# A change to a kernel

A Trainium2 kernel in raw Bass. Each change is traced through the code before it is run; then its result is given, and at the end why.

## The inputs

From the reference program:

~~~python
D_MODEL = 2048
BATCH = 1
SEQ = 256
DEPTH = 2
GRID_W = 64
EPS = 1e-6
ATT_HEADS = 8
ATT_KV_HEADS = 2
ATT_HEAD_DIM = D_MODEL // 16
ROPE_THETA = 10000.0
Q_BLOCK = 128
ML_HEADS = 4
ML_HEAD_DIM = D_MODEL // 8
ML_CHUNK = 128
CONV_W = 5
POOL_WINDOWS = (2, 4, 8, 16)
POOL_GROUPS = 4
POOL_DIM = D_MODEL // POOL_GROUPS
PEER_HEADS = 8
PEER_NKEYS = 128
PEER_EXPERTS = PEER_NKEYS * PEER_NKEYS
PEER_TOPK = 16
PEER_DKEY = 256
PEER_BLOCK = 128
N_EVEN = (DEPTH + 1) // 2
N_ODD = DEPTH // 2
ATT_Q = ATT_HEADS * ATT_HEAD_DIM
ATT_KV = ATT_KV_HEADS * ATT_HEAD_DIM
ML_W = ML_HEADS * ML_HEAD_DIM
N_GATE_COLS = 4 * ML_HEADS
MIX_W = ATT_Q + ML_W
IN_SPLITS = [ATT_Q, ATT_Q + ATT_KV, ATT_Q + 2 * ATT_KV, ATT_Q + 2 * ATT_KV + 2 * ML_W,
             ATT_Q + 2 * ATT_KV + 3 * ML_W, ATT_Q + 2 * ATT_KV + 4 * ML_W]
IN_WIDTH = ATT_Q + 2 * ATT_KV + 4 * ML_W + N_GATE_COLS
kernel_name = 'hybrid_gqa_mlstm_pool_peer_encoder'
_drawn_inputs = setup_inputs
def setup_inputs(seed: int = 0) -> dict:
    key = jax.random.key(seed)
    ks = jax.random.split(key, 20)
    f32 = jnp.float32
    nrm = lambda k, shape, scale: jax.random.normal(k, shape, f32) * scale
    gain = lambda k, shape: 1.0 + 0.02 * jax.random.normal(k, shape, f32)
    f_bias = jnp.linspace(3.0, 6.0, ML_HEADS, dtype=f32)
    zeros_h = jnp.zeros((ML_HEADS,), f32)
    gate_base = jnp.concatenate([zeros_h, f_bias, zeros_h, f_bias])
    return {
        'x': nrm(ks[0], (BATCH, SEQ, D_MODEL), 1.0),
        'norm_mix_g': gain(ks[1], (DEPTH, D_MODEL)),
        'norm_ffn_g': gain(ks[2], (DEPTH, D_MODEL)),
        'w_in': nrm(ks[3], (N_EVEN, D_MODEL, IN_WIDTH), D_MODEL ** -0.5),
        'b_gate': gate_base[None, :] + nrm(ks[4], (N_EVEN, N_GATE_COLS), 0.1),
        'conv_w': nrm(ks[5], (N_EVEN, CONV_W, 2 * ML_W), CONV_W ** -0.5),
        'q_gain': gain(ks[6], (N_EVEN, ATT_HEAD_DIM)),
        'k_gain': gain(ks[7], (N_EVEN, ATT_HEAD_DIM)),
        'ml_gain': gain(ks[8], (N_EVEN, ML_W)),
        'w_out': nrm(ks[9], (N_EVEN, MIX_W, D_MODEL), MIX_W ** -0.5),
        'pool_w': nrm(ks[10], (N_ODD, POOL_GROUPS, POOL_DIM, POOL_DIM), POOL_DIM ** -0.5),
        'layer_scale': gain(ks[11], (N_ODD, D_MODEL)),
        'peer_wq': nrm(ks[12], (DEPTH, D_MODEL, PEER_HEADS * PEER_DKEY), D_MODEL ** -0.5),
        'peer_keys': nrm(ks[13], (DEPTH, PEER_HEADS, 2, PEER_NKEYS, PEER_DKEY // 2), (PEER_DKEY // 2) ** -0.5),
        'peer_u': nrm(ks[14], (DEPTH, PEER_EXPERTS, D_MODEL), D_MODEL ** -0.5),
        'peer_v': nrm(ks[15], (DEPTH, PEER_EXPERTS, D_MODEL), PEER_HEADS ** -0.5),
        'norm_f': gain(ks[16], (D_MODEL,)),
    }
def setup_inputs(seed=0):
    import zlib
    import numpy as np
    out = dict(_drawn_inputs(seed))
    spreads = {}
    factors = {'q_gain': 4.66,
     'k_gain': 4.803,
     'layer_scale': 26.133,
     'norm_f': 24.415,
     'ml_gain': 10.47,
     'norm_ffn_g': 2.932}
    for name, (base, spread) in spreads.items():
        noise = np.random.default_rng([zlib.crc32(name.encode()), seed]).standard_normal(out[name].shape)
        drawn = base * np.exp(spread * noise) if base else spread * noise
        out[name] = __import__('jax').numpy.asarray(drawn.astype(out[name].dtype))
    for name, factor in factors.items():
        out[name] = (out[name] * factor).astype(out[name].dtype)
    return out
~~~

## The kernel

This version passes the check below. Parts that the changes do not touch are left out, as marked.

~~~python
import math
from contextlib import ExitStack
import concourse.bass as bass
from concourse import mybir
fp32 = mybir.dt.float32
u32 = mybir.dt.uint32
ALU = mybir.AluOpType
ACT = mybir.ActivationFunctionType
X = mybir.AxisListType.X
P = 128
D = 2048
TB = 2
S = TB * P
KC = D // P
LAYERS = 2
EPS = 1e-6
AH, AKV, AD = 8, 2, 128
# ... lines 18 to 20 left out
PH, PK, NK = 8, 16, 128
EXPERTS = NK * NK
NEG = -3.0e38
BANK = 512
R_AK = 0
# ... lines 26 to 34 left out
NO = D // BANK
MC = MD // P
HALF = KC // 2
WR = 3
UT0, UT1, UP = 6, 7, 3
VD, VG = 1024, D - 1024
VH = VD // 2
VR, DR = 8, 4
POOLW = (2, 4, 8, 16)
HK = PH * PK
BAND = (0, P - max(POOLW) // 2)
LAST_T0 = 16
# ... lines 47 to 50 left out
QT = 4
QUADS = P // QT
W_AT, V_AT, VD_AT, T_AT = 8192, 0, 4096, 40960
# ... lines 54 to 60 stand in the diff
            return ctx.enter_context(nc.sbuf_tensor(name, shape, dt))
        h = sb("h", [P, TB, D])
        xnT = sb("xnT", [P, KC, S])
        gB = sb("gB", [P, D])
        cst = sb("cst", [P, 9 * P])
        ident, tri_f, tri_b, ones = (cst[:, i * P:(i + 1) * P] for i in range(4))
        masks = cst[:, 4 * P:6 * P].rearrange("p (d r) -> p d r", d=2)
        rope_c = cst[:, 6 * P:7 * P].rearrange("p (t a f) -> p t a f", t=TB, a=2)
# ... lines 69 to 79 stand in the diff
        psum += [ctx.enter_context(nc.psum_tensor(f"bank{i}", [P, BANK], fp32)) for i in range(4, 8)]
        def carver(at, end):
            place = [at]
# ... lines 83 to 98 left out
        wqb = carver(W_AT + 2 * KC * P * 2, ARENA)(2, KC, 2 * P)
# ... lines 100 to 117 left out
        def ring(at, n):
            return [arena[:, at + i * D:at + (i + 1) * D] for i in range(n)]
        U = [ring(0, UT0), ring(W_AT + P * P, 2) + [fifth] + ring(0, 4)]
        UX = ring(UT0 * D, 2) + [gB[:, :]]
        UXT = [a.rearrange("p (c n) -> p c n", c=KC) for a in ring(OUT_AT + D, 2)]
        sT = carver(T_AT, ARENA)(3, P)
        wq_slots = [wqb[:, 0], wqb[:, 1]]
        xns = [xn0, xn1]
        place = [P]
        def spare(*shape):
            n = math.prod(shape)
            v = cst[:, place[0]:place[0] + n]
            place[0] += n
            assert place[0] <= 8 * P
            names = "abcd"[:len(shape)]
            return v if len(shape) == 1 else v.rearrange(
                f"p ({' '.join(names)}) -> p {' '.join(names)}", **{c: d for c, d in zip(names[:-1], shape[:-1])})
        gates = spare(GROUPS, PK)
        act = spare(TB, HK)
        diag = act.rearrange("p t (b n) -> p (t b) n", b=1)
# ... lines 138 to 143 stand in the diff
        vdense = carver(VD_AT, W_AT)(DR, VD)
        goh1 = gB[:, 0:2 * QT * P].rearrange("p (b i n) -> p b i n", b=2, i=QT)
        goh2 = gB[:, 2 * QT * P:4 * QT * P].rearrange("p (b i n) -> p b i n", b=2, i=QT)
        poolw = carver(W_AT, ARENA)(4, 4, BANK)
        carve = carver(OUT_AT + D, T_AT)
        PM = carve(4, TB, S)
        lsB = carve(D)
        ytmp = eq.rearrange("p q k a -> p (q k a)").rearrange("p (a b) -> p a b", a=2)
        idx_all = sb("idx_all", [P, GROUPS, PK], u32)
        i16 = sb("i16", [P, 4, PK], u32)
        pos = sb("pos", [P, TB, PK], u32)
        ab = sb("ab", [P, TB, 2, PK], u32)
        yT = carver(W_AT, ARENA)(KC, S)
        nrm0 = yT.rearrange("p a b -> p (a b)").rearrange("p (t d) -> p t d", t=TB)
        wslot = [carver(a, ARENA)(HALF, BANK) for a in (W_AT + KC * S, OUT_AT, OUT_AT + HALF * BANK)]
        raw = carver(0, W_AT)(TB, RAW)
        carve = carver(2 * W_AT, OUT_AT)
        mqkT = carve(2 * MH * MC, S + 2 * PAD)
        cv = carve(2, S)
# ... lines 163 to 182 left out
        aT = carve(AKV + AH, S)
        Pb = carve(2, S)
        PT = carve(2, 2, P)
        carve = carver(at, OUT_AT)
        kw = carve(TB, MH, MD)
        Csb = carve(2, MC, MD + 1)
        Isb = carve(2, MD + 1)
# ... lines 190 to 198 stand in the diff
            q_sq q_ms q_root rope_done atp_mm atp_ready sc_mm nmax p_exp p_ready pt_mm pt_ready pv_mm yt_ready
            s_mm a_ready at_mm at_ready c_mm c_ready i_mm i_ready n_mm comb_done
            y_sq y_ms y_root mo_sig hm_ready ymt_mm ymt_ready part_done part_added out_mm h_ready
            q_mm q_ready sc_done sc_free bd_ready ex_done idx_ready
            xp_ready ux_tp ux_ev ux_mm picked dot_done gelu_done w_ready st_mm st_ready hot_act hot_dve spread_mm spread_ev diag_ready diag_mm
            vd_used vacc_done dense_done acc_evac
            pool_mm pool_act pool_dve py_mm h1_ready fin_ready
# ... lines 206 to 208 left out
        ld_wq = [s["ld_wq0"], s["ld_wq1"]]
# ... lines 210 to 220 left out
        vd_got = [ctx.enter_context(nc.semaphore(f"vd_got{i}")) for i in range(DR)]
        gathered = [(0, hk) for hk in range(ND)]
        for i in range(HK - ND):
# ... lines 224 to 229 stand in the diff
            return r if r < 2 else r + 2
        class Steps:
            def __init__(self):
                self.n = 0
            def link(self, eng, ins):
                self.n += 1
                ins.then_inc(s["dve"], 1)
                eng.wait_ge(s["dve"], self.n)
# ... lines 238 to 243 left out
        LAST_HALF = 2 * N_IN + 2 * NO - 1 + WR
        def half_read(i):
            c, m = i // 2, i - 2 * N_IN
            if m >= NO:
                return s["out_mm"], m - NO + 1
# ... lines 249 to 257 left out
        def _(sp):
            def load_half(i, src):
                if i >= WR:
# ... lines 261 to 268 stand in the diff
                sp.dma_start(wq_slots[slot].rearrange("p k c -> p (k c)"), wq[L, hd]).then_inc(ld_wq[slot], 16)
            sp.dma_start(h[:, 0, :], x[0:P, :]).then_inc(s["ld_x0"], 16)
            gain(0)
            sp.dma_start(cst[:], consts).then_inc(s["ld_c"], 16)
            sp.dma_start(h[:, 1, :], x[P:S, :]).then_inc(s["ld_x1"], 16)
            for i in range(2):
                load_half(i, w_proj[i // 2, i % 2])
            sp.dma_start(wg, w_gates.rearrange("p (k c) -> p k c", k=KC)).then_inc(s["ld_small"], 16)
            sp.dma_start(bgB, b_gate.partition_broadcast(P)).then_inc(s["ld_small"], 16)
            sp.dma_start(cvw, conv_w).then_inc(s["ld_small"], 16)
            sp.dma_start(gB_q, q_gain.partition_broadcast(P)).then_inc(s["ld_small"], 16)
            sp.dma_start(gB_k, k_gain.partition_broadcast(P)).then_inc(s["ld_small"], 16)
            sp.dma_start(mlg, ml_gain.partition_broadcast(P)).then_inc(s["ld_small"], 16)
            for i in range(2, 2 * N_IN):
                load_half(i, w_proj[i // 2, i % 2])
                if i == 4:
                    gain(1)
            for m in range(2 * NO):
                load_half(2 * N_IN + m, w_out[m])
                if m == NO + 1:
                    sp.wait_ge(s["ymt_ready"], 2 * TB)
                    sp.wait_ge(s["yt_ready"], AU)
                    sp.dma_start(keysT, keys[0].rearrange("p (a n) -> p a n", a=2 * PH)).then_inc(s["ld_keys"], 16)
                    for hd in range(2):
                        load_wq(0, hd)
            sp.wait_ge(s["out_mm"], NO + 1)
# ... lines 295 to 302 stand in the diff
                    sp.wait_ge(s["dot_done"], (L + 1) * NDOT)
                sp.dma_start(vdense[:, n % DR], pvd[L][n]).then_inc(vd_got[n % DR], 16)
            for L in range(LAYERS):
                for hd in range(2, PH):
                    sp.wait_ge(s["q_mm"], EVENTS * L + hd + 1)
                    load_wq(L, hd)
                for n in range(NK):
# ... lines 310 to 326 stand in the diff
                    cols = slice(c * D // 2, (c + 1) * D // 2)
                    sp.dma_start(out[t * P:(t + 1) * P, cols], h[:, t, cols]).then_inc(s["out_done"], 16)
            sp.wait_ge(s["out_done"], 16 * 2 * TB)
        @block.gpsimd
        def _(pool):
            def row(n):
                return idx_all[:, n // PK, n % PK:n % PK + 1]
            def gather_u(L, n):
                if n % PK == 0:
                    pool.wait_ge(s["idx_ready"], ROUTES * (L + 1) if n // HK else ROUTES * L + n // PK + 1)
                if on_pe(n):
                    i = turns.index(n)
                    if i >= UP:
                        pool.wait_ge(s["ux_tp"], 4 * (L * NUX + i - UP + 1))
                    elif i == 2:
                        pool.wait_ge(s["xn_ready"], 4 * L + 4)
                    elif L:
                        pool.wait_ge(s["py_mm"], 8)
                    else:
                        pool.wait_ge(s["out_mm"], TB * NO)
# ... lines 347 to 351 left out
                if t == 0:
                    if d >= UT0:
                        pool.wait_ge(s["dot_done"], L * NDOT + d - UT0 + 1)
                    elif L == 0:
                        pool.wait_ge(s["out_mm"], TB * NO if d >= 4 else 1)
# ... lines 357 to 369 left out
            def gather_v(L, m):
                t, hk = gathered[m]
                if m >= VR + ND:
                    pool.wait_ge(s["vacc_done"], L * NV + m - VR - ND + 1)
# ... lines 374 to 386 left out
                    gather_u(L, n)
                for m in range(ROWS):
                    gather_v(L, m)
# ... lines 390 to 417 stand in the diff
                    activation(xnT[:, 4 * q:4 * q + 4, t * P:(t + 1) * P],
                               psum[turn_bank(o, t) + q][:, :].rearrange("p (a b) -> p a b", a=4), ACT.Copy
                               ).then_inc(s["xt_act"], 1)
            def evac_raw(r):
                for t in range(TB):
                    e.wait_ge(s["raw_done"], TB * r + t + 1)
                    activation(raw[:, t, r * BANK:(r + 1) * BANK], psum[4 + t][:, :], ACT.Copy
                               ).then_inc(s["raw_evac"], 1)
            e.wait_ge(s["one_set"], 1)
            for t in range(TB):
                norm(0, t)
# ... lines 429 to 433 left out
            activation(elog, eabs, ACT.Exp, scale=-1.0).then_inc(s["elog_done"], 1)
# ... lines 435 to 445 left out
            for t in range(TB):
                for i in range(AKV + AH):
                    if t + i:
                        e.wait_ge(s["q_sq"], (AKV + AH) * t + i)
                    activation(sqt[:, 0:AD], raw[:, t, R_AK + i * AD:R_AK + (i + 1) * AD], ACT.Square,
                               accum_out=sq1[:, t, i:i + 1]).then_inc(s["q_sq"], 1)
            e.wait_ge(s["q_ms"], 1)
            activation(sq1, sq1, ACT.Sqrt).then_inc(s["q_root"], 1)
            def silu(c):
                e.wait_ge(s["conv_done"], c + 1)
                activation(mqkT[:, c, PAD:PAD + S], cv[:, c % 2], ACT.Silu).then_inc(s["silu_done"], 1)
            def attention(i):
                if i < AU:
# ... lines 459 to 461 left out
                    activation(Pb[:, i % 2], psum[SC_BANK[i % 2]][:, 0:S], ACT.Exp,
                               bias=nmx[:, i % 2:i % 2 + 1], scale=AD ** -0.5,
                               accum_out=psm[:, i % 2:i % 2 + 1]).then_inc(s["p_exp"], 1)
                if 1 <= i <= AU:
# ... lines 466 to 469 left out
                    activation(PT[:, u % 2], psum[1][:, 0:S].rearrange("p (a b) -> p a b", a=2),
                               ACT.Copy).then_inc(s["pt_ready"], 1)
# ... lines 472 to 477 left out
            for g in range(8 * N_MQK):
# ... lines 479 to 488 left out
                if hf == 1:
                    e.wait_ge(s["mqk_done"], 4 * n + i + 1)
                    activation(mqkT[:, 4 * n + i, PAD:PAD + S], psum[4 + i][:, 0:S], ACT.Copy).then_inc(s["mqk_evac"], 1)
# ... lines 492 to 500 left out
            for t in range(TB):
                for hp in range(2):
                    e.wait_ge(s["ktp_done"], 2 * t + hp + 1)
                    for i in range(2):
                        hd = 2 * hp + i
                        activation(kw[:, t, hd], psum[6 + hp][:, i * MD:(i + 1) * MD], ACT.Copy,
                                   scale=expo[:, 32 + 4 * t + hd:33 + 4 * t + hd]).then_inc(s["kw_ready"], 1)
            evac_raw(N_QKV + 1)
            def mlstm(i):
                if i < MU:
                    for c in range(MC):
# ... lines 512 to 514 left out
                        activation(Csb[:, i % 2, c], psum[2 + c][:, 0:MD + 1], ACT.Copy).then_inc(s["c_ready"], 1)
                if i:
# ... lines 517 to 521 left out
                    activation(AT[:, u % 2], psum[1][:, 0:2 * P].rearrange("p (a b) -> p a b", a=2),
                               ACT.Copy).then_inc(s["at_ready"], 1)
# ... lines 524 to 527 left out
                    activation(Isb[:, u % 2], psum[2][:, 0:MD + 1], ACT.Copy,
                               scale=expo[:, w:w + 1]).then_inc(s["i_ready"], 1)
# ... lines 530 to 537 left out
            for t in range(TB):
                for hd in range(MH):
                    e.wait_ge(*((s["y_sq"], MH * t + hd) if t + hd else (s["q_sq"], TB * (AKV + AH))))
                    activation(sqt, hm[:, t, hd], ACT.Square, accum_out=sq2[:, t, hd:hd + 1]).then_inc(s["y_sq"], 1)
            e.wait_ge(s["y_ms"], 1)
            activation(sq2, sq2, ACT.Sqrt).then_inc(s["y_root"], 1)
# ... lines 544 to 568 left out
            def stage_xn(L, t):
                e.wait_ge(s["xn_ready"], 2 + 4 * L + t + 1)
                if t:
                    e.wait_ge(s["dot_done"], L * NDOT + ND0)
                else:
                    e.wait_ge(s["xt_act"], 4 * (2 + L))
                    e.wait_ge(s["xt_dve"], 4 * (2 + L))
                for n in range(4):
                    activation(psum[n][:, :], xns[t][:, n * BANK:(n + 1) * BANK], ACT.Copy).then_inc(s["xp_ready"], 1)
            def turn_u(L, i):
                if i >= 2:
                    e.wait_ge(s["ux_mm"], L * NUX + i - 1)
                for b in range(4):
                    e.wait_ge(s["ux_tp"], 4 * (L * NUX + i) + b + 1)
                    activation(UXT[i % 2][:, 4 * b:4 * b + 4], psum[4][:, :].rearrange("p (a b) -> p a b", a=4),
                               ACT.Copy).then_inc(s["ux_ev"], 1)
# ... lines 585 to 589 left out
            def turned(L, t):
                e.wait_ge(s["st_mm"], TB * L + t + 1)
                activation(sT, psum[6][:, 0:3 * P].rearrange("p (a b) -> p a b", a=3), ACT.Copy).then_inc(s["st_ready"], 1)
            def one_hots(L, q):
# ... lines 594 to 599 left out
                for x, oh in enumerate((oh1, oh2)):
                    for i in range(QT):
                        t = QT * q + i
                        ins = activation(oh[:, b, i], iota, ACT.Square, scale=-1.0, bias=sT[:, x, t:t + 1])
                    marks.append(mark(ins))
                for x, oh in enumerate((oh1, oh2)):
                    e.wait_ge(s["act"], marks[x])
                    flat = oh[:, b].rearrange("p i n -> p (i n)")
                    ins = activation(flat, flat, ACT.Relu, scale=-1.0, bias=1.0)
                e.wait_ge(s["act"], mark(ins))
                for i in range(QT):
                    t = QT * q + i
                    ins = activation(oh2[:, b, i], oh2[:, b, i], ACT.Copy, scale=sT[:, 2, t:t + 1])
                ins.then_inc(s["hot_act"], 1)
            def diagonal(L, i):
                if i >= DG:
                    e.wait_ge(s["diag_mm"], L * ND + i - DG + 1)
                activation(diag[:, i % DG], ident, ACT.Copy, scale=wv[:, 0, i:i + 1]).then_inc(s["diag_ready"], 1)
            def spread_out(L, t, q):
                e.wait_ge(s["spread_mm"], QUADS * (TB * L + t) + q + 1)
                activation(W[t][:, QT * q:QT * q + QT], psum[4 + q % 2][:, :].rearrange("p (a b) -> p a b", a=QT), ACT.Copy
# ... lines 621 to 630 stand in the diff
                route_exp(L, 0, 0, 1)
                if L:
                    norm(1 + 2 * L, 1)
                    route_q(L, 1, 0, 1)
                else:
                    route_q(L, 1, 0, 1)
                    norm(1 + 2 * L, 1)
# ... lines 638 to 660 left out
                gelu(L, 1)
                turned(L, 1)
                for q in range(QUADS):
# ... lines 664 to 689 stand in the diff
                    vec.scalar_tensor_tensor(dst[:, cols], h[:, t, cols], rs[:, tt], gB[:, cols], ALU.mult, ALU.mult
                                             ).then_inc(s["fin_ready" if o == 4 else "xn_ready"], 1)
            def evac_xt(o, t):
                for q in (1, 3):
                    v.wait_ge(s["tp_done"], 8 * o + 4 * t + q + 1)
                    vec.tensor_copy(xnT[:, 4 * q:4 * q + 4, t * P:(t + 1) * P],
                                    psum[turn_bank(o, t) + q][:, :].rearrange("p (a b) -> p a b", a=4)).then_inc(s["xt_dve"], 1)
            vec.memset(one, 1.0).then_inc(s["one_set"], 1)
            vec.memset(mqkT[:, :, 0:PAD], 0.0)
            link(vec.memset(mqkT[:, :, PAD + S:], 0.0))
            for t in range(TB):
                norm(0, t)
            for t in range(TB):
                evac_xt(0, t)
            v.wait_ge(s["ld_small"], 6 * 16)
            v.wait_ge(s["gates_mm"], 1)
            g_ps = psum[6][:, 0:TB * 4 * MH].rearrange("p (t c) -> p t c", t=TB)
            vec.tensor_tensor(gsb.rearrange("p t d x m -> p t (d x m)"), g_ps,
                              bgB.unsqueeze(1).to_broadcast([P, TB, 4 * MH]), ALU.add).then_inc(s["gsum"], 1)
# ... lines 709 to 751 left out
            vec.tensor_scalar(sq1, sq1, 1.0 / AD, EPS, ALU.mult, ALU.add).then_inc(s["q_ms"], 1)
            v.wait_ge(s["q_root"], 1)
            link(vec.reciprocal(sq1, sq1))
            for t in range(TB):
                for i in range(AKV + AH):
                    hv = raw[:, t, R_AK + i * AD:R_AK + (i + 1) * AD]
# ... lines 758 to 760 left out
            def rotate(t):
                n = AKV + AH
                src = raw[:, t, R_AK:R_AK + n * AD].rearrange("p (n a x f) -> p n a x f", n=n, a=2, x=2)
                dst = qkr.rearrange("p (n a x f) -> p n a x f", n=n, a=2, x=2)
# ... lines 765 to 825 left out
            vec.tensor_scalar(kk, kk, MD ** -0.5, None, ALU.mult).then_inc(s["kscaled"], 1)
            v.wait_ge(s["em_ready"], 1)
            for i in range(MU + 1):
                if i < MU:
# ... lines 830 to 833 left out
                    vec.tensor_tensor(A[:, i % 2], psum[0][:, 0:P].unsqueeze(1).to_broadcast([P, 2, P]),
                                      Em[:, t, :, hd], ALU.mult).then_inc(s["a_ready"], 1)
# ... lines 836 to 856 left out
            vec.tensor_scalar(sq2, sq2, 1.0 / MD, EPS, ALU.mult, ALU.add).then_inc(s["y_ms"], 1)
# ... lines 858 to 865 left out
            for t in range(TB):
                hf_ = hm[:, t].rearrange("p m c -> p (m c)")
                vec.tensor_tensor(hf_, hf_, raw[:, t, R_MO:RAW], ALU.mult).then_inc(s["hm_ready"], 1)
            for n in range(NO):
                v.wait_ge(s["part_done"], n + 1)
                hv = h[:, 1, n * BANK:(n + 1) * BANK]
                vec.tensor_tensor(hv, psum[4 + n][:, :], hv, ALU.add).then_inc(s["part_added"], 1)
            def add_mixer(t):
                if t:
                    v.wait_ge(s["part_added"], NO)
                for i in range(NO):
                    n = NO - 1 - i if t else i
                    v.wait_ge(s["out_mm"], NO * t + i + 1)
                    hv = h[:, t, n * BANK:(n + 1) * BANK]
                    vec.tensor_tensor(hv, psum[n][:, :], hv, ALU.add).then_inc(s["h_ready"], 1)
# ... lines 881 to 933 left out
            def route_experts(L, r, t0, t1):
# ... lines 935 to 952 left out
                vec.scalar_tensor_tensor(of_route(idx_all[:, :, :].rearrange("p (t g) k -> p t g k", t=TB), r, tsl),
                                         i1, float(NK), i2, ALU.mult, ALU.add).then_inc(s["idx_ready"], 1)
# ... lines 955 to 962 left out
            def dot(L, n):
# ... lines 964 to 972 left out
                vec.tensor_tensor_reduce(out=u, in0=u, in1=low[:, :] if staged else xns[t], scale=1.0, scalar=0.0, op0=ALU.mult, op1=ALU.add,
                                         accum_out=act[:, t, hk:hk + 1]).then_inc(s["dot_done"], 1)
            def pick(L, i):
# ... lines 976 to 979 left out
                vec.tensor_tensor_reduce(out=picked[:, i % 4], in0=psum[5][:, i % 4 * P:(i % 4 + 1) * P], in1=ident, scale=1.0, scalar=0.0,
                                         op0=ALU.mult, op1=ALU.add, accum_out=act[:, 0, n:n + 1]).then_inc(s["picked"], 1)
# ... lines 982 to 985 left out
            def add_v(L, j):
# ... lines 987 to 989 left out
                if j >= 2:
                    v.wait_ge(s["vacc_done"], L * NV + (j if gathered[m - 1][0] == t else j - 1))
                acc = h[:, t, VD:D]
                vec.scalar_tensor_tensor(acc, vslots[m % VR], wv[:, t, hk:hk + 1], acc, ALU.mult, ALU.add
                                         ).then_inc(s["vacc_done"], 1)
            def add_diagonals(L):
                v.wait_ge(s["diag_mm"], (L + 1) * ND)
                for c in range(2):
                    hv = h[:, 0, VD + c * VG // 2:VD + (c + 1) * VG // 2]
                    ins = vec.tensor_tensor(hv, psum[6 + c][:, 0:VG // 2], hv, ALU.add)
                link(ins)
            def one_hots(L, q):
# ... lines 1002 to 1006 left out
                ts = slice(QT * q, QT * q + QT)
                vec.tensor_tensor(goh1[:, b], iota.unsqueeze(1).to_broadcast([P, QT, P]),
                                  sT[:, 0, ts].unsqueeze(2).to_broadcast([P, QT, P]), ALU.is_equal)
                for i in range(QT):
# ... lines 1011 to 1022 stand in the diff
                    cols = slice(g * BANK, (g + 1) * BANK)
                    link(vec.tensor_tensor(ytmp[:, g % 2], psum[g][:, :], lsB[:, cols], ALU.mult))
                    vec.tensor_tensor(h[:, t, cols], h[:, t, cols], ytmp[:, g % 2], ALU.add).then_inc(s["h1_ready"], 1)
# ... lines 1026 to 1035 stand in the diff
                norm(1 + 2 * L, 0)
                evac_xt(1 + L, 0)
                route_halves(L, 0, 0, 1)
# ... lines 1039 to 1074 left out
                        if j == PH and k == 5:
                            weigh(L, 0)
                weigh(L, 1)
# ... lines 1078 to 1092 stand in the diff
            tr = nc.tensor.transpose
            def transpose_xn(o, norm_o, t, src):
                pe.wait_ge(s["xn_ready"], TB * norm_o + t + 1)
                for q in range(4):
                    if 4 * o + 2 * t:
                        pe.wait_ge(s["xt_act" if q % 2 == 0 else "xt_dve"], 4 * o + 2 * t)
                    for i in range(4):
                        k = 4 * q + i
                        ins = tr(psum[turn_bank(o, t) + q][:, i * P:(i + 1) * P], src[:, k * P:(k + 1) * P], ident)
                    ins.then_inc(s["tp_done"], 1)
            def straight_half(i, r, hf, middle=None, after=None):
                slot, got = w_half(i)
                pe.wait_ge(w_got[slot], got)
                for t in range(TB):
                    if hf == 0 and r:
                        pe.wait_ge(s["raw_evac"], TB * (r - 1) + t + 1)
                    for k in range(HALF):
                        ins = mm(psum[4 + t][:, :], xnT[:, HALF * hf + k, t * P:(t + 1) * P], wslot[slot][:, k],
# ... lines 1111 to 1119 left out
            pe.wait_ge(s["ld_c"], 16)
            for t in range(TB):
                transpose_xn(0, 0, t, nrm0[:, t])
            pe.wait_ge(s["xt_act"], 4)
            pe.wait_ge(s["xt_dve"], 4)
            straight_half(0, 0, 0)
            pe.wait_ge(s["ld_small"], 6 * 16)
# ... lines 1127 to 1223 left out
            def mlstm(i):
                if i < MU:
# ... lines 1226 to 1235 left out
                    for c in range(MC):
# ... lines 1237 to 1240 left out
                        mm(psum[2 + c][:, MD:MD + 1], kwc, ones[:, 0:1], start=True, stop=True).then_inc(s["c_mm"], 1)
# ... lines 1242 to 1337 left out
            def project_pooled(t, g):
                if t:
                    pe.wait_ge(s["h1_ready"], g + 1)
                else:
                    pe.wait_ge(s["pool_act"], g + 1)
                    pe.wait_ge(s["pool_dve"], g + 1)
# ... lines 1344 to 1365 left out
            def turn(L, t):
                pe.wait_ge(s["w_ready"], TB * L + t + 1)
                pe.wait_ge(s["q_ready"], EVENTS * (L + 1))
                for i, src in enumerate((i12[:, t, 0].rearrange("p g k -> p (g k)"),
                                         i12[:, t, 1].rearrange("p g k -> p (g k)"), wv[:, t])):
                    ins = tr(psum[6][:, i * P:(i + 1) * P], src, ident)
                ins.then_inc(s["st_mm"], 1)
            def spread(L, t, q):
# ... lines 1374 to 1378 left out
                for i in range(QT):
                    ins = mm(psum[4 + q % 2][:, i * P:(i + 1) * P], o1[:, q % 2, i], o2[:, q % 2, i], start=True, stop=True)
                ins.then_inc(s["spread_mm"], 1)
            def diagonal(L, i):
                pe.wait_ge(v_got[i % VR], L * 16 * ROWS // VR + landed(i, VR))
                pe.wait_ge(s["diag_ready"], L * ND + i + 1)
                for c in range(2):
                    ins = mm(psum[6 + c][:, 0:VG // 2], diag[:, i % DG], vslots[i % VR][:, c * VG // 2:(c + 1) * VG // 2],
# ... lines 1387 to 1413 stand in the diff
                transpose_xn(1 + L, 1 + 2 * L, 0, xn0)
                pe.wait_ge(s["ld_keys"], 16 * (L + 1))
                pe.wait_ge(s["xt_act"], 4 * (1 + L) + 2)
                pe.wait_ge(s["xt_dve"], 4 * (1 + L) + 2)
# ... lines 1418 to 1431 left out
                pe.wait_ge(s["xt_act"], 4 * (2 + L))
                pe.wait_ge(s["xt_dve"], 4 * (2 + L))
# ... lines 1434 to 1476 left out
def kernel(**inputs):
# ... lines 1478 to 1481 left out
    def tiles(w, halves):
        n = w.shape[1] // BANK
        return w.reshape(halves, KC // halves, P, n, BANK).transpose(3, 0, 2, 1, 4).reshape(n, halves, P, -1)
    def by_second_key(v):
        return v.reshape(NK, NK, D)[:, :, :VD].transpose(1, 0, 2)
# ... lines 1487 to 1490 left out
    cols = [w_in[:, aq:ak], w_in[:, :aq], w_in[:, ak:av], w_in[:, av:mq], w_in[:, mq:mv], w_in[:, mv:mo]]
    w_proj = np.concatenate(cols, 1)
    consts, poolm = _constants(np)
    arrays = {
# ... lines 1495 to 1498 left out
        "w_gates": w_in[:, mo:].reshape(KC, P, 4 * MH).transpose(1, 0, 2).reshape(P, -1),
        "w_out": tiles(a["w_out"][0], 2).transpose(1, 0, 2, 3).reshape(2 * NO, P, -1),
        "b_gate": a["b_gate"][0],
        "conv_w": a["conv_w"][0].reshape(CW, 4 * MH, P).transpose(2, 1, 0).reshape(P, -1),
        "q_gain": a["q_gain"][0],
# ... lines 1504 to 1509 stand in the diff
        "keys": a["peer_keys"].reshape(LAYERS, 2 * PH, NK, P).transpose(0, 3, 1, 2).reshape(LAYERS, P, -1),
        "pu0": a["peer_u"][0], "pvg0": a["peer_v"][0][:, VD:], "pvd0": by_second_key(a["peer_v"][0]),
        "pu1": a["peer_u"][1], "pvg1": a["peer_v"][1][:, VD:], "pvd1": by_second_key(a["peer_v"][1]),
# ... lines 1513 to 1519 left out
    args.append(nc.dram_tensor("out", (S, D), fp32, kind="ExternalOutput").ap())
    hybrid_encoder(nc, *args)
    r = run_bass_kernel_spmd(nc, [arrays], core_ids=[0])
    return r.results[0]["out"].reshape(1, S, D)
~~~

## The check

Each version is built for the chip and then run in the instruction-level simulator with its race detector on. The run must end, and the outputs must be finite and agree with the reference within bounds. A version can fail by a data race, a semaphore race, a deadlock, NaN or inf, wrong values, a read of memory that it has not written, or a refusal by the build. The simulator fills memory that was never written with NaN and refuses most reads of bytes that still belong to an earlier tile.

## Change 1, to the kernel above

~~~diff
--- before.py
+++ after.py
@@ -54,7 +54,7 @@
 ARENA = 41344
 OUT_AT = 33152
 def hybrid_encoder(nc, x, consts, poolm, w_proj, w_gates, w_out, b_gate, conv_w, q_gain, k_gain,
-                   ml_gain, gains, layer_scale, pool_w, wq, keys, pu0, pvg0, pvd0, pu1, pvg1, pvd1, out):
+                   ml_gain, gains, pool_gain, layer_scale, pool_w, wq, keys, pu0, pvg0, pvd0, pu1, pvg1, pvd1, out):
     pu, pvg, pvd = [pu0, pu1], [pvg0, pvg1], [pvd0, pvd1]
     with ExitStack() as ctx:
         def sb(name, shape, dt=fp32):
@@ -69,11 +69,10 @@
         rope_s = cst[:, 7 * P:8 * P].rearrange("p (t a f) -> p t a f", t=TB, a=2)
         iota = cst[:, 8 * P:9 * P]
         iota16 = iota[:, 0:PK]
-        stat = sb("stat", [P, 14])
+        stat = sb("stat", [P, 16])
         ss, ms, rt, rs = (stat[:, 2 * i:2 * i + 2] for i in range(4))
-        ROOT_LOADS = ((0, 0), (2, 1), (4, 1))
-        one, root_load = stat[:, 8:9], stat[:, 9:9 + len(ROOT_LOADS)]
-        ss_half, ms_half = stat[:, 12:13], stat[:, 13:14]
+        one, root_load = stat[:, 8:9], stat[:, 9:12]
+        ss_dense, ms_dense = stat[:, 12:14], stat[:, 14:16]
         arena = sb("arena", [P, ARENA])
         low = ctx.enter_context(nc.psum_tensor("low", [P, 4 * BANK], fp32))
         psum = [low[:, i * BANK:(i + 1) * BANK] for i in range(4)]
@@ -138,6 +137,7 @@
         wv = spare(TB, HK)
         b16, bd, ex = spare(TB, PK), spare(TB, PK), spare(TB, PK)
         exs, exr = spare(TB), spare(TB)
+        gT = spare(KC)
         xnT_flat = xnT[:, :, :].rearrange("p k s -> p (k s)")
         vslots = [xnT_flat[:, i * VG:(i + 1) * VG] for i in range(4)]
         vslots += [arena[:, V_AT + i * VG:V_AT + (i + 1) * VG] for i in range(VR - 4)]
@@ -190,9 +190,9 @@
         num2 = carve(MD + 1)
         A = carve(2, 2, P)
         AT = carve(2, 2, P)
-        names = """ld_x0 ld_x1 ld_c ld_small ld_gain ld_keys ld_wq0 ld_wq1 ld_pool ld_pm ld_scale out_done
+        names = """ld_x0 ld_x1 ld_c ld_small ld_gain ld_keys ld_wq0 ld_wq1 ld_pool0 ld_pool1 ld_pool2 ld_pool3 ld_pm ld_pg ld_scale out_done
             w_got0 w_got1 w_got2 w_used
-            one_set sq_half sq_done ms_done root_done xn_ready tp_done xt_act xt_dve
+            one_set sq_dense sq_done ms_done root_done xn_ready tp_done xt_act xt_dve
             gates_mm gsum eabs_done elog_done ln_done lf_ready cum_done scol_ready srow_done
             expi_ready expo_done em_sub em_ready
             raw_done raw_evac mqk_done mqk_evac conv_done silu_done kscaled ktp_done kw_ready
@@ -224,6 +224,8 @@
             gathered += [(1, i), (0, ND + i)]
         gathered += [(1, hk) for hk in range(HK - ND, HK)]
         NV = len(gathered) - ND
+        def pace(n):
+            return (NV - 3) * (n - 2) // NK - (NK - n) // 4
         def landed(m, ring):
             return 16 * (m // ring + 1)
         def pe_event(r):
@@ -261,8 +263,8 @@
                     sp.wait_ge(*half_read(i - WR))
                 sp.dma_start(wslot[i % WR].rearrange("p k c -> p (k c)"), src).then_inc(w_got[i % WR], 16)
             def gain(o):
-                if o:
-                    sp.wait_ge(s["xn_ready"], TB * o)
+                if o == 1:
+                    sp.wait_ge(s["xn_ready"], TB)
                 sp.dma_start(gB[:], gains[o].partition_broadcast(P)).then_inc(s["ld_gain"], 16)
             def load_wq(L, hd):
                 slot = hd % 2
@@ -295,8 +297,8 @@
             slot, _ = w_half(LAST_HALF)
             sp.dma_start(wslot[slot].rearrange("p k c -> p (k c)"), w_out[NO]).then_inc(w_got[slot], 16)
             def load_vd(L, n):
-                if n > 8:
-                    sp.wait_ge(s["vacc_done"], L * NV + (NV - 8) * (n - 3) // NK)
+                if pace(n) > 0:
+                    sp.wait_ge(s["vacc_done"], L * NV + pace(n))
                 if n >= DR:
                     sp.wait_ge(s["vd_used"], L * (NK - 1) + n - DR + 1)
                 else:
@@ -310,17 +312,20 @@
                     load_vd(L, n)
                     if n == 16:
                         sp.wait_ge(s["spread_mm"], TB * QUADS * (L + 1))
-                        gain(2 + 2 * L)
+                        gain(3 + L)
                 if L == 0:
                     sp.wait_ge(s["dense_done"], 1)
                     sp.dma_start(PM.rearrange("p g t s -> p (g t s)"), poolm).then_inc(s["ld_pm"], 16)
+                    sp.dma_start(gT, pool_gain).then_inc(s["ld_pg"], 16)
                     sp.wait_ge(s["vacc_done"], NV - 2)
-                    sp.dma_start(poolw, pool_w.rearrange("p (g k c) -> p g k c", g=4, k=4)).then_inc(s["ld_pool"], 16)
-                    sp.dma_start(lsB, layer_scale.partition_broadcast(P)).then_inc(s["ld_scale"], 16)
+                    for g in range(4):
+                        sp.dma_start(poolw[:, g].rearrange("p k c -> p (k c)"), pool_w[:, g * D:(g + 1) * D]
+                                     ).then_inc(s[f"ld_pool{g}"], 16)
+                        if g == 0:
+                            sp.dma_start(lsB, layer_scale.partition_broadcast(P)).then_inc(s["ld_scale"], 16)
                     load_wq(1, 0)
                     sp.dma_start(keysT, keys[1].rearrange("p (a n) -> p a n", a=2 * PH)).then_inc(s["ld_keys"], 16)
                     load_wq(1, 1)
-                    gain(3)
             for t in range(TB):
                 for c in range(2):
                     sp.wait_ge(s["fin_ready"], 2 * t + c + 1)
@@ -390,28 +395,31 @@
         @block.scalar
         def _(e):
             activation = nc.scalar.activation
+            def square_gathered(o, t):
+                e.wait_ge(s["vacc_done"], NV * (o // 2) - LAST_T0 * (1 - t))
+                activation(xns[0][:, t * VG:(t + 1) * VG], h[:, t, VD:D], ACT.Square, accum_out=ss[:, t:t + 1]).then_inc(s["sq_done"], 1)
+            def add_dense(o, t):
+                e.wait_ge(s["dense_done"], o // 2)
+                for c in range(2):
+                    activation(h[:, t, c * VH:(c + 1) * VH], psum[2 * t + c][:, 0:VH], ACT.Copy).then_inc(s["acc_evac"], 1)
+                e.wait_ge(s["acc_evac"], NO * (o // 2 - 1) + 2 * t + 2)
+                activation(xns[1][:, t * VD:(t + 1) * VD], h[:, t, 0:VD], ACT.Square, accum_out=ss_dense[:, t:t + 1]
+                           ).then_inc(s["sq_dense"], 1)
             def norm(o, t):
                 dst = nrm0[:, t] if o == 0 else xns[t]
-                if (o, t) in ROOT_LOADS:
-                    i = ROOT_LOADS.index((o, t))
-                    activation(root_load[:, i:i + 1], one, ACT.Sqrt)
                 if o == 0:
+                    if t == 0:
+                        activation(root_load[:, 0:1], one, ACT.Sqrt)
                     e.wait_ge(s["ld_x1" if t else "ld_x0"], 16)
                 elif o == 1:
                     e.wait_ge(s["h_ready"], NO * (t + 1))
                 elif o == 3:
                     e.wait_ge(s["h1_ready"], 4 * (t + 1))
                     e.wait_ge(s["pool_mm"], KC // 2)
-                else:
-                    e.wait_ge(s["acc_evac"], NO * (o // 2 - 1) + 2 * t + 2)
-                    e.wait_ge(s["vacc_done"], NV * (o // 2) - LAST_T0 * (1 - t))
-                cols = slice(VD if t and o in (2, 4) else 0, D)
-                activation(dst[:, cols], h[:, t, cols], ACT.Square, accum_out=ss[:, t:t + 1]).then_inc(s["sq_done"], 1)
+                if o in (0, 1, 3):
+                    activation(dst, h[:, t, :], ACT.Square, accum_out=ss[:, t:t + 1]).then_inc(s["sq_done"], 1)
                 e.wait_ge(s["ms_done"], TB * o + t + 1)
                 activation(rt[:, t:t + 1], ms[:, t:t + 1], ACT.Sqrt).then_inc(s["root_done"], 1)
-            def square_dense(o):
-                e.wait_ge(s["acc_evac"], NO * (o // 2))
-                activation(xns[1][:, 0:VD], h[:, 1, 0:VD], ACT.Square, accum_out=ss_half).then_inc(s["sq_half"], 1)
             def evac_xt(o, t):
                 for q in (0, 2):
                     e.wait_ge(s["tp_done"], 8 * o + 4 * t + q + 1)
@@ -621,10 +629,13 @@
                            ).then_inc(s["spread_ev"], 1)
             for L in range(LAYERS):
                 if L:
+                    e.wait_ge(s["ld_pg"], 16)
                     for n in range(0, KC // 2, 2):
                         e.wait_ge(s["pool_mm"], n + 1)
-                        activation(xnT[:, 2 * n:2 * n + 2], psum[n][:, :].rearrange("p (a b) -> p a b", a=2), ACT.Copy
-                                   ).then_inc(s["pool_act"], 1)
+                        for i in range(2):
+                            c = 2 * n + i
+                            ins = activation(xnT[:, c], psum[n][:, i * S:(i + 1) * S], ACT.Copy, scale=gT[:, c:c + 1])
+                        ins.then_inc(s["pool_act"], 1)
                 norm(1 + 2 * L, 0)
                 evac_xt(1 + L, 0)
                 route_q(L, 0, 0, 1)
@@ -664,26 +675,44 @@
                     if q % (QUADS // ND) == 0:
                         diagonal(L, q // (QUADS // ND))
                     spread_out(L, 1, q)
-                norm(2 + 2 * L, 0)
-                square_dense(2 + 2 * L)
-                norm(2 + 2 * L, 1)
+                o = 2 + 2 * L
+                activation(root_load[:, 1 + L:2 + L], one, ACT.Sqrt)
+                add_dense(o, 0)
+                square_gathered(o, 0)
+                norm(o, 0)
+                add_dense(o, 1)
+                square_gathered(o, 1)
+                norm(o, 1)
         @block.vector
         def _(v):
             st = Steps()
             vec = nc.vector
             def link(ins):
                 st.link(v, ins)
-            def norm(o, t):
+            def mean_square(o, t):
                 tt = slice(t, t + 1)
                 v.wait_ge(s["sq_done"], TB * o + t + 1)
-                if t and o in (2, 4):
-                    ins = vec.scalar_tensor_tensor(ms[:, tt], ss[:, tt], 1.0 / D, ms_half, ALU.mult, ALU.add)
+                if o in (2, 4):
+                    v.wait_ge(s["sq_dense"], TB * (o // 2 - 1) + t + 1)
+                    link(vec.tensor_scalar(ms_dense[:, tt], ss_dense[:, tt], 1.0 / D, EPS, ALU.mult, ALU.add))
+                    ins = vec.scalar_tensor_tensor(ms[:, tt], ss[:, tt], 1.0 / D, ms_dense[:, tt], ALU.mult, ALU.add)
                 else:
                     ins = vec.tensor_scalar(ms[:, tt], ss[:, tt], 1.0 / D, EPS, ALU.mult, ALU.add)
                 ins.then_inc(s["ms_done"], 1)
+            def scale_pooling(t):
+                v.wait_ge(s["root_done"], TB * 2 + t + 1)
+                link(vec.reciprocal(rs[:, t:t + 1], rt[:, t:t + 1]))
+                if t == 0:
+                    v.wait_ge(s["ld_pm"], 16)
+                rows = PM[:, :, t, BAND[t]:S]
+                vec.tensor_scalar(rows, rows, rs[:, t:t + 1], None, ALU.mult).then_inc(s["xn_ready"], 1)
+            def norm(o, t):
+                tt = slice(t, t + 1)
+                if o in (0, 1, 3):
+                    mean_square(o, t)
                 v.wait_ge(s["root_done"], TB * o + t + 1)
                 link(vec.reciprocal(rs[:, tt], rt[:, tt]))
-                v.wait_ge(s["ld_gain"], 16 * (o + 1))
+                v.wait_ge(s["ld_gain"], 16 * (o if o > 2 else o + 1))
                 dst = nrm0[:, t] if o == 0 else h[:, t, :] if o == 4 else xns[t]
                 for c in range(2) if o == 4 else range(1):
                     cols = slice(c * D // 2, (c + 1) * D // 2) if o == 4 else slice(0, D)
@@ -1011,12 +1040,6 @@
                     t = QT * q + i
                     ins = vec.tensor_scalar(goh2[:, b, i], iota, sT[:, 1, t:t + 1], sT[:, 2, t:t + 1], ALU.is_equal, ALU.mult)
                 ins.then_inc(s["hot_dve"], 1)
-            def add_dense(L):
-                v.wait_ge(s["dense_done"], L + 1)
-                for t in range(TB):
-                    for c in range(2):
-                        hv = h[:, t, c * VH:(c + 1) * VH]
-                        vec.tensor_tensor(hv, psum[2 * t + c][:, 0:VH], hv, ALU.add).then_inc(s["acc_evac"], 1)
             def add_pooled(t):
                 for g in range(4):
                     v.wait_ge(s["py_mm"], 4 * t + g + 1)
@@ -1026,10 +1049,13 @@
             add_mixer(0)
             for L in range(LAYERS):
                 if L:
+                    v.wait_ge(s["ld_pg"], 16)
                     for n in range(1, KC // 2, 2):
                         v.wait_ge(s["pool_mm"], n + 1)
-                        vec.tensor_copy(xnT[:, 2 * n:2 * n + 2], psum[n][:, :].rearrange("p (a b) -> p a b", a=2)
-                                        ).then_inc(s["pool_dve"], 1)
+                        for i in range(2):
+                            c = 2 * n + i
+                            ins = vec.tensor_scalar(xnT[:, c], psum[n][:, i * S:(i + 1) * S], gT[:, c:c + 1], None, ALU.mult)
+                        ins.then_inc(s["pool_dve"], 1)
                     v.wait_ge(s["ld_scale"], 16)
                     add_pooled(0)
                     v.wait_ge(s["h1_ready"], 4)
@@ -1078,15 +1104,20 @@
                 for q in range(QUADS):
                     one_hots(L, q)
                 add_diagonals(L)
+                o = 2 + 2 * L
                 for j in range(NV):
                     add_v(L, j)
-                    if j == NV - 10:
-                        add_dense(L)
-                    if j == NV - 6:
-                        norm(2 + 2 * L, 0)
-                        v.wait_ge(s["sq_half"], L + 1)
-                        link(vec.tensor_scalar(ms_half, ss_half, 1.0 / D, EPS, ALU.mult, ALU.add))
-                norm(2 + 2 * L, 1)
+                    if j == NV - 4:
+                        mean_square(o, 0)
+                    if j == NV - 3 and L == 0:
+                        scale_pooling(0)
+                if L:
+                    norm(o, 0)
+                mean_square(o, 1)
+                if L:
+                    norm(o, 1)
+                else:
+                    scale_pooling(1)
         @block.tensor
         def _(pe):
             mm = nc.tensor.matmul
@@ -1387,27 +1418,30 @@
                              start=i == 0, stop=i == ND - 1)
                 ins.then_inc(s["diag_mm"], 1)
             def dense(L, n):
+                if n == 0:
+                    for t in range(TB):
+                        for c in range(2):
+                            mm(psum[2 * t + c][:, 0:VH], ident, h[:, t, c * VH:(c + 1) * VH], start=True, stop=False)
                 pe.wait_ge(vd_got[n % DR], L * 16 * NK // DR + landed(n, DR))
                 for t in range(TB):
                     for c in range(2):
                         ins = mm(psum[2 * t + c][:, 0:VH], W[t][:, :, n], vdense[:, n % DR, c * VH:(c + 1) * VH],
-                                 start=n == 0, stop=n == NK - 1)
+                                 start=False, stop=n == NK - 1)
                 ins.then_inc(s["dense_done" if n == NK - 1 else "vd_used"], 1)
             for L in range(LAYERS):
                 if L:
-                    pe.wait_ge(s["ld_pm"], 16)
                     pe.wait_ge(s["acc_evac"], 4)
                     for t in range(TB):
                         pe.wait_ge(s["xn_ready"], 4 + t + 1)
                         for n in range(KC // 2):
                             for i in range(2):
                                 c = 2 * n + i
-                                ins = mm(psum[n][:, i * S + BAND[t]:(i + 1) * S], xns[t][:, c * P:(c + 1) * P],
+                                ins = mm(psum[n][:, i * S + BAND[t]:(i + 1) * S], h[:, t, c * P:(c + 1) * P],
                                          PM[:, c // 4, t, BAND[t]:S], start=t == 0 and i == 0, stop=t == 1 and i == 1)
                             if t:
                                 ins.then_inc(s["pool_mm"], 1)
-                    pe.wait_ge(s["ld_pool"], 16)
                     for g in range(4):
+                        pe.wait_ge(s[f"ld_pool{g}"], 16)
                         project_pooled(0, g)
                 else:
                     project_mlstm(1, 3)
@@ -1504,6 +1538,7 @@
         "k_gain": a["k_gain"][0],
         "ml_gain": a["ml_gain"][0],
         "gains": np.stack([a["norm_mix_g"][0], a["norm_ffn_g"][0], a["norm_mix_g"][1], a["norm_ffn_g"][1], a["norm_f"]]),
+        "pool_gain": a["norm_mix_g"][1].reshape(KC, P).T,
         "layer_scale": a["layer_scale"][0],
         "pool_w": a["pool_w"][0].reshape(4, 4, P, BANK).transpose(2, 0, 1, 3).reshape(P, -1),
         "wq": a["peer_wq"].reshape(LAYERS, KC, P, PH, 2 * P).transpose(0, 3, 2, 1, 4).reshape(LAYERS, PH, P, -1),
~~~

### Trace

1. Hunks in order.
 - Signature: `pool_gain` after `gains`.
 - `stat` goes from 14 to 16 columns, with `ss_dense`, `ms_dense` and three root loads.
 - `gT = spare(KC)` takes a piece of `cst`.
 - Semaphores: `ld_pool0..3` and `ld_pg` come in, and `sq_dense` replaces `sq_half`.
 - `pace(n)` replaces the throttle in `load_vd`.
 - `gain` waits only for o = 1; gains 0, 1, 3, 4 are loaded.
 - SP loads `gT`, and `poolw` in four pieces.
 - Scalar: `square_gathered` and `add_dense` (banks 0-3 copied to h); pool evacuation scales by `gT`.
 - Vector: `mean_square`, `scale_pooling` (PM scaled by rs); `add_dense` removed.
 - PE: `dense` seeds banks 0-3 with `ident` times h; pooling reads h and no longer waits on `ld_pm`.
 - Host array `pool_gain`.

2. Space and names. In `stat`, ss, ms, rt, rs fill 0..7, `one` 8, `root_load` 9..11, `ss_dense` 12..13, `ms_dense` 14..15: exactly 16. For `spare`, start 128, gates 256 (GROUPS = 16 from TB*PH; its line is left out), act 256, wv 256, three of 32, two of 2, then `gT` 16: end 1012, within 1024. These bytes were `rope_s`, read only in the first mixer. The `gT` DMA follows `sp.wait_ge(s["dense_done"], 1)`, so that reader is long past. Host order `gains, pool_gain, layer_scale` matches the signature; `gT[p, c]` is gain[c*128+p].

3. Gains. The wait becomes `16 * (o if o > 2 else o + 1)`: o=0 16, o=1 32, o=3 48, o=4 64, matching four loads. Can gain(3) overwrite gB in use at L=0, n=16? `sp.wait_ge(s["spread_mm"], TB * QUADS * (L + 1))` puts it after PE read the last one-hots, and norm 1 is earlier still. At L=1 the gather into the gB slot waits `xn_ready` 4L+4 = 8. The count is norm 0 two, norm 1 two, `scale_pooling` two, norm 3 two: 8 follows norm 3's gB read.

4. `pace` and deadlock. The visible part gives NV = 256 - ND. For ND = 16, NV = 240: pace(3) = 1 - 31, no wait; pace(16) = 25 - 28, no wait; pace(64) = 114 - 16 = 98; pace(127) = 237*125//128 = 231. The vector first blocks on the dense result at `if j == NV - 4: mean_square(o, 0)`, with vacc already NV-3 = 237. For any ND, (NV-3)*125//128 stays at or below NV-3, so the last dense block loads, `dense_done` arrives, and no cycle forms. Slot reuse still rests on `vd_used`, and the first four loads on `dot_done`.

5. Is the PE seed racing with readers of `low`? The seed in `dense` comes before `pe.wait_ge(vd_got...)`, which used to carry `dot_done`. Staged dots read banks 0-3 through `low`. PE has however run `turn(L, 1)`, which waits `w_ready` TB*L+2. That follows `weigh(L, 1)` on the vector, after gelu and the dots. Dense reads W[1], which exists only after `spread(L, 1, ...)`, itself downstream of that turn. The call site is left out, but dense cannot use W[1] earlier. The order holds without `vd_got`.

6. Does the seed read a finished h? At L=0, PE passed `transpose_xn` with `xn_ready` 4; norm(1,1) follows root_done, which follows the scalar's `h_ready` 8. At L=1, `xn_ready` 8 follows `h1_ready` 8. Later vector writes during dense, by `add_diagonals` and `add_v`, touch only VD..D, while the seed reads 0..1023. Disjoint.

7. PSUM flags. The seed has start=True over VH = 512 columns, the whole bank, one per (t, c), so four banks each have one group. The Trainium skill's PSUM page says the first matmul must clear the bits and that later ones without the flag accumulate where a bit is set; the seed sets every column's bits. All later matmuls have `start=False`, so the sum is h + dense. `ident` sits at cst 0..127, below the spares.

8. Evacuation. Scalar waits `dense_done` o//2, copies two banks, then waits `acc_evac` 4*(o//2-1)+2t+2: 2, 4, then 6, 8, against one increment per copy. The square therefore reads landed h. The copy overwrites what the seed read, but matmuls complete in order and `dense_done` is on the last. PE's next writes to banks 0-3 follow `acc_evac` 4.

9. Scratch. Squares go to xns[1][t*VD..] and xns[0][t*VG..], after the dots. The earlier code also wrote both there in this phase, beside the same PM, poolw and lsB loads. Norm 3 rewrites them after `ms_done`, which follows both sums.

10. Sums. `sq_done` reaches 2o+t+1 for each o: norms 0, 1, 3 and `square_gathered` at 2, 4. `sq_dense` waits 1, 2, 3, 4. The gathered square for t=0 waits vacc NV-16, the old bound; t=1 waits all NV. EPS is added once, in `ms_dense`, and the `link` orders that before the `scalar_tensor_tensor`.

11. Scalar and vector against each other at L=0: vector reaches vacc 237 and waits sq_done 5. Scalar has needed dense_done and 224, so it supplies it, gets ms_done 5, and gives root_done 5. Vector does j=237, then `scale_pooling(0)`, which waits `ld_pm`; SP issues that after dense_done alone. Vector adds 238 and 239; scalar's t=1 sum follows, then ms_done 6, root_done 6. SP's NV-2 = 238 is met before. At L=1 norm(4,0) waits root_done 9, which is already owed; it overwrites h[:,0], whose squares scalar has read.

12. Pooling mathematics. Output is the sum over tokens of h*rs*gain*PM. PM's partition is the token, so rs multiplies PM rows; gain is per output partition at evacuation. Linear, so equal. The scaled part `BAND[t]:S` is exactly what the matmul reads.

13. Does PE still see PM's DMA and a complete h? `xn_ready` 5 comes from the vector instruction that waited `ld_pm` and rewrote those rows; t=1's follows it on the same queue. h[:,0] and h[:,1] are complete by `root_done` 5 and 6. `add_pooled(0)` writes h after `py_mm`, which follows every pooling matmul on PE.

14. Pool evacuation: two half-bank instructions, the increment on the second; the skill calls these queues strict FIFO. `project_pooled(0, g)` waits g+1 on both counters, covering chunks 4g..4g+3 and bank g. Each `poolw[:, g]` has its own semaphore, and `pool_w[:, g*D:...]` matches the (g, k, n) host layout. Scalar operands [P,1] are legal.

15. Weighing. No fault was found. The riskiest new access is the seed into banks 0-3 ahead of `vd_got`; `pe.wait_ge(s["w_ready"], TB * L + t + 1)` in `turn` closes it, with the dense call site unseen. The removed `ld_pm` wait is replaced through `xn_ready`. The forecast is a pass.

Verdict before the run: it passes the check (chance of passing: 86 in 100).

### Result

The version passed the check.

## Why change 1 passed

A near version failed with a semaphore race:

~~~text
SemaphoreRace: PE (I-16281) waits for semaphore $108 ld_pool >= 16, which can be met by SP (I-512) (incremented it to 16) and also by SP (I-516) (incremented it to 64): on hardware the wait may pass after either.
~~~

From that version to this one:

~~~diff
--- before.py
+++ after.py
@@ -191,5 +191,5 @@
         A = carve(2, 2, P)
         AT = carve(2, 2, P)
-        names = """ld_x0 ld_x1 ld_c ld_small ld_gain ld_keys ld_wq0 ld_wq1 ld_pool ld_pm ld_pg ld_scale out_done
+        names = """ld_x0 ld_x1 ld_c ld_small ld_gain ld_keys ld_wq0 ld_wq1 ld_pool0 ld_pool1 ld_pool2 ld_pool3 ld_pm ld_pg ld_scale out_done
             w_got0 w_got1 w_got2 w_used
             one_set sq_dense sq_done ms_done root_done xn_ready tp_done xt_act xt_dve
@@ -321,5 +321,5 @@
                     for g in range(4):
                         sp.dma_start(poolw[:, g].rearrange("p k c -> p (k c)"), pool_w[:, g * D:(g + 1) * D]
-                                     ).then_inc(s["ld_pool"], 16)
+                                     ).then_inc(s[f"ld_pool{g}"], 16)
                         if g == 0:
                             sp.dma_start(lsB, layer_scale.partition_broadcast(P)).then_inc(s["ld_scale"], 16)
@@ -1442,5 +1442,5 @@
                                 ins.then_inc(s["pool_mm"], 1)
                     for g in range(4):
-                        pe.wait_ge(s["ld_pool"], 16 * (g + 1))
+                        pe.wait_ge(s[f"ld_pool{g}"], 16)
                         project_pooled(0, g)
                 else:
~~~

The easiest break is the pooling weights' load. Before the change one DMA filled `poolw` and PE waited once for 16, so nothing else could meet that wait. Now SP issues four DMAs without a wait between them, and PE starts `project_pooled(0, g)` as soon as piece g is there.

The near version counted all four on one `ld_pool` and waited for `16 * (g + 1)`. Its message says that the wait for 16 can be met by I-512, which brought the count to 16, and also by I-516, which brought it to 64. Those values fit the first and last of four increments of 16. The rule is in the message, and the Trainium skill's DMA page gives the mechanism: up to 16 engines finish independently, so a later DMA's early completions can fill an earlier one's count, and issue order gives no completion order. PE could then read a piece of `poolw` that has not landed.

Here `.then_inc(s[f"ld_pool{g}"], 16)` and `pe.wait_ge(s[f"ld_pool{g}"], 16)` give each DMA its own semaphore. Sixteen is that DMA's full increment, and no other instruction adds to it. `lsB`, issued among them, counts on `ld_scale`. The pass and the near failure are simulator results; the chip was not run.

The trace in hindsight. The forecast was right. Step 14 touched the deciding place with "Each `poolw[:, g]` has its own semaphore", but did not say that a shared count would have failed, and step 15 ranked the PSUM seed as riskier.

Step 5 rests on the unprinted dense call site and the unprinted increment of `w_ready`; step 2 takes GROUPS = 16 and step 4 takes ND = 16 as assumptions. Step 9 leans on the earlier code's scratch use. The pass shows that the checker found no race or stall there; it settles nothing about a chip.

To carry over. When one DMA load is split into several in flight so that a consumer can start early, check that each piece has its own semaphore: thresholds below the full total on a shared count do not say which piece has landed when nothing orders the pieces.
